# Modulated attention and pooling block with gated residual output, eight cores

A Trainium2 kernel in raw Bass for eight cores, and a series of changes to it. Each change is traced through the code, then its result is given.

Each core handles two batch items; `work` lists two context tiles and then `NT` latent tiles of 128 rows per item. `Tracker.emit` records every instruction with the `Buf`s it reads and writes, turns each hazard not already covered, other than PE after PE, into a wait on an engine or DMA semaphore, and `replay_engine` issues each engine's list in emission order. The prologue multiplies the conditioning vectors with staged `w_mod` blocks to get `gs` and `sh`, and the early latent tiles do the same for the gate. Each tile is loaded into an `xt` slot, normalised into `xsb`, transposed by DMA into `hT[k % 3]` and modulated. `attend` interleaves the scores, Exp and value matmuls of tile `k` with the projections of tile `k + 1`, the norm of tile `k + 2` and the output stage of the tile before, taking PSUM banks in least recently touched order.

## The inputs

The reference program's inputs, by name, type and shape, before any split over the cores:

~~~text
x: float32 [16, 4096, 1024]
c: float32 [16, 1024]
ctx: float32 [16, 256, 1024]
c_ctx: float32 [1024]
w_mod: float32 [1, 1024, 3072]
b_mod: float32 [1, 3072]
norm_pre_g: float32 [1, 1024]
norm_post_g: float32 [1, 1024]
w_in: float32 [1, 1024, 5632]
pool_w: float32 [1, 4, 128, 128]
pool_scale: float32 [1, 512]
sink: float32 [1, 16]
w_branch_a: float32 [1, 512, 1024]
w_branch_b: float32 [1, 1024, 1024]
w_out: float32 [1, 1024, 1024]
~~~

## The kernel

This version passes the check below.

~~~python
import numpy as np
from contextlib import ExitStack
import concourse.bass as bass
import concourse.mybir as mybir
from concourse.ap import AP
from concourse.bass_utils import run_bass_kernel_spmd
F32 = mybir.dt.float32
BF16 = mybir.dt.bfloat16
AF = mybir.ActivationFunctionType
ALU = mybir.AluOpType
D = 1024
NCORES = 8
BPC = 2
CTX = 256
EPS = 1e-6
HP = [0, 4, 1, 5, 2, 6, 3, 7, 8, 12, 9, 13, 10, 14, 11, 15]
POOL_WINDOWS = (2, 4, 8, 16)
ENGINES = ("pe", "act", "dve", "pool", "sp")
class Buf:
    __slots__ = ("name", "last_w", "readers", "excl", "touch")
    def __init__(self, name, excl=False):
        self.name = name
        self.last_w = None
        self.readers = []
        self.touch = 0
        self.excl = excl
class Tracker:
    def __init__(self):
        self.ops = {e: [] for e in ENGINES}
        self.count = {}
        self.known = {e: {} for e in ENGINES}
        self.snap = {}
        self.opn = 0
    def _need(self, eng, ev, waits):
        if ev is None:
            return
        key, val = ev
        if eng == "pe" and key == "pe":
            return
        if self.known[eng].get(key, 0) >= val:
            return
        if val > self.count.get(key, 0):
            raise RuntimeError(f"pending event {ev} needed by {eng}")
        waits[key] = max(waits.get(key, 0), val)
    def _apply_waits(self, eng, waits):
        kn = self.known[eng]
        for key, val in waits.items():
            if kn.get(key, 0) < val:
                kn[key] = val
            sn = self.snap.get((key, val))
            if sn:
                for k2, v2 in sn.items():
                    if kn.get(k2, 0) < v2:
                        kn[k2] = v2
    def emit(self, eng, fn, reads=(), writes=(), inc=True, dma_sem=None):
        waits = {}
        self.opn += 1
        for b in reads:
            b.touch = self.opn
        for b in writes:
            b.touch = self.opn
        for b in reads:
            self._need(eng, b.last_w, waits)
            if b.excl:
                for r in b.readers:
                    if r[0] != eng:
                        self._need(eng, r, waits)
        for b in writes:
            self._need(eng, b.last_w, waits)
            for r in b.readers:
                self._need(eng, r, waits)
        self._apply_waits(eng, waits)
        if dma_sem is not None:
            self.count[dma_sem] = self.count.get(dma_sem, 0) + 16
            ev = (dma_sem, self.count[dma_sem])
            incspec = (dma_sem, 16)
        elif inc:
            self.count[eng] = self.count.get(eng, 0) + 1
            ev = (eng, self.count[eng])
            incspec = (eng, 1)
        else:
            ev = (eng, self.count.get(eng, 0) + 1)
            incspec = None
        self.snap[ev] = dict(self.known[eng])
        for b in reads:
            b.readers.append(ev)
        for b in writes:
            b.last_w = ev
            b.readers = []
        self.ops[eng].append((sorted(waits.items()), fn, incspec))
        return ev
    def barrier(self):
        allv = dict(self.count)
        for eng in ENGINES:
            waits = {}
            for key, val in allv.items():
                if val > 0 and self.known[eng].get(key, 0) < val:
                    if eng == "pe" and key == "pe":
                        continue
                    waits[key] = val
            self._apply_waits(eng, waits)
            if waits:
                self.ops[eng].append((sorted(waits.items()), None, None))
    def final_wait(self, eng, keys):
        waits = {k: self.count[k] for k in keys if self.count.get(k, 0) > 0}
        self._apply_waits(eng, waits)
        self.ops[eng].append((sorted(waits.items()), None, None))
    def replay_engine(self, eng, eobj, sems):
        for waits, fn, incspec in self.ops[eng]:
            for key, val in waits:
                eobj.wait_ge(sems[key], val)
            if fn is None:
                continue
            ins = fn(eobj)
            if incspec is not None:
                ins.then_inc(sems[incspec[0]], incspec[1])
def rope_tables(L):
    nt = L // 128
    t = np.arange(L)
    row = (t // 64).astype(np.float64)
    col = (t % 64).astype(np.float64)
    freqs = 10000.0 ** (-np.arange(16, dtype=np.float64) / 16.0)
    out = np.zeros((L, 2, 2, 2, 16), np.float64)
    for a, pos in enumerate((row, col)):
        ang = (pos.astype(np.float32)[:, None] * freqs.astype(np.float32)[None, :]).astype(np.float32).astype(np.float64)
        out[:, 0, a, 0, :] = np.cos(ang)
        out[:, 0, a, 1, :] = np.cos(ang)
        out[:, 1, a, 0, :] = -np.sin(ang)
        out[:, 1, a, 1, :] = np.sin(ang)
    return out.reshape(nt, 128, 128).astype(np.float32)
def band_tables():
    ss = np.arange(128)[:, None]
    tt = np.arange(128)[None, :]
    eye = (ss == tt).astype(np.float64)
    mid = np.zeros((128, 4, 128), np.float64)
    edge = np.zeros((128, 4, 4, 8), np.float64)
    for g, w in enumerate(POOL_WINDOWS):
        h = w // 2
        mid[:, g, :] = ((ss >= tt - h) & (ss < tt + h)) / w - eye
        lo = np.maximum(tt - h, 0)
        edge[:, g, 0, :] = (((ss >= lo) & (ss < tt + h)) / (tt + h - lo) - eye)[:, 0:8]
        hi = np.minimum(tt + h, 128)
        edge[:, g, 1, :] = (((ss >= tt - h) & (ss < hi)) / (hi - (tt - h)) - eye)[:, 120:128]
        edge[:, g, 2, :] = (((ss - 128 >= tt - h) & (ss - 128 < tt + h)) / w)[:, 0:8]
        edge[:, g, 3, :] = (((ss + 128 >= tt - h) & (ss + 128 < tt + h)) / w)[:, 120:128]
    return np.concatenate([mid.reshape(128, 512), edge.reshape(128, 128)], axis=1).astype(np.float32)
def build_program(L, STOP=0):
    NT = L // 128
    nc = bass.Bass("TRN2", target_bir_lowering=False)
    def din(name, shape):
        return nc.dram_tensor(name, list(shape), F32, kind="ExternalInput").ap()
    x_d = din("x", [BPC, L, D])
    ctx_d = din("ctx", [BPC, CTX, D])
    cT_d = din("cT", [128, 32])
    wall_d = din("w_all", [16, 128, 4096])
    poolw_d = din("pool_w", [128, 512])
    wmod_d = din("w_mod", [6, 128, 4096])
    cst_d = din("cst", [128, 44])
    pscale_d = din("pool_scale", [1, 512])
    sink_d = din("sink", [1, 16])
    rope_d = din("rope", [NT, 128, 128])
    band_d = din("band", [128, 640])
    y_d = nc.dram_tensor("y", [BPC, L, D], F32, kind="ExternalOutput").ap()
    ggs_d = nc.dram_tensor("gg_scr", [BPC, D], F32, kind="ExternalOutput").ap()
    tr = Tracker()
    E = tr.emit
    es = ExitStack()
    semkeys = list(ENGINES)
    def pstep(t):
        return t[:].ap[0][0]
    def view(t, off, dims):
        a = t[:]
        return AP(a.tensor, a.offset + off, [[a.ap[0][0], 128]] + [list(d) for d in dims])
    def pview(t, p0, pn, off, dims):
        a = t[p0:p0 + pn]
        return AP(a.tensor, a.offset + off, [[a.ap[0][0], pn]] + [list(d) for d in dims])
    with es:
        def sb(name, shape, dt, stack=es):
            return stack.enter_context(nc.sbuf_tensor("s_" + name, list(shape), dt))
        W = sb("W", [128, 11, 8, 512], BF16)
        Wa = sb("Wa", [128, 4, D], BF16)
        Wb = sb("Wb", [128, 2, 8, 512], BF16)
        Wo = sb("Wo", [128, 2, 8, 512], BF16)
        band = sb("band", [128, 640], BF16)
        mh = sb("mh", [128, 1], F32)
        gs = sb("gs", [128, 32], F32)
        sh = sb("sh", [128, 32], F32)
        gg = sb("gg", [128, D], F32)
        esink = sb("esink", [128, 16], F32)
        kTc = sb("kTc", [128, 2, CTX], BF16)
        vc = sb("vc", [128, 2, 4, 66], BF16)
        NPB = 8
        pball = es.enter_context(nc.psum_tensor("pball", [128, NPB * 512], F32))
        pbuf = [Buf(f"pb{i}", excl=True) for i in range(NPB)]
        busy = set()
        def claim(js):
            tr.opn += 1
            for j in js:
                pbuf[j].touch = tr.opn
        def next_bank():
            j = min((q for q in range(NPB) if q not in busy), key=lambda q: pbuf[q].touch)
            claim([j])
            return pball[:, j * 512:(j + 1) * 512], pbuf[j]
        def next_pair():
            j = min((q for q in range(NPB - 1) if not busy & {q, q + 1}), key=lambda q: max(pbuf[q].touch, pbuf[q + 1].touch))
            claim([j, j + 1])
            return j, [pbuf[j], pbuf[j + 1]]
        def hold_pair():
            j, bufs = next_pair()
            busy.update((j, j + 1))
            return j, bufs
        def release(j):
            busy.difference_update((j, j + 1))
        def pbv(j, off, dims):
            return view(pball, j * 512 + off, dims)
        B = {}
        def bf(name):
            if name not in B:
                B[name] = Buf(name)
            return B[name]
        dma_sems = []
        def dsem(name):
            if name not in dma_sems:
                dma_sems.append(name)
            return name
        E("pool", lambda e: e.memset(mh[:], -0.5), writes=[bf("mh")])
        def ld(dst_ap, src_ap, bname):
            s_ = dsem("d_" + bname)
            E("sp", lambda e: e.dma_start(out=dst_ap, in_=src_ap), writes=[bf(bname)], dma_sem=s_)
        NX = 4
        NR = 3
        NPT = 6
        xs_ = [sb(f"xt{i}", [128, D], F32) for i in range(NX)]
        ropet = [sb(f"ropet{i}", [128, 128], F32) for i in range(2)]
        xsb = sb("xsb", [128, D], BF16)
        hT = [sb(f"hT{i}", [128, 8, 128], BF16) for i in range(3)]
        qrot = sb("qrot", [128, D], BF16)
        yb = sb("yb", [128, D], BF16)
        krot = sb("krot", [128, 256], BF16)
        rt1 = sb("rt1", [128, 512], F32)
        rt2 = sb("rt2", [128, 512], F32)
        qT = sb("qT", [128, 8, 128], BF16)
        kT = [sb(f"kT{i}", [128, 2, 128], BF16) for i in range(NR)]
        Vr = [sb(f"Vr{i}", [128, 4, 66], BF16) for i in range(NR)]
        xa = [sb(f"xa{i}", [128, 512], BF16) for i in range(NR)]
        Gb = sb("Gb", [128, D], BF16)
        Gbr = sb("Gbr", [128, 512], F32)
        Ga = sb("Ga", [128, 512], BF16)
        Tm = sb("Tm", [128, 4, 512], BF16)
        PT = [sb(f"PT{i}", [128, 2, 512], BF16) for i in range(NPT)]
        pooled = sb("pooled", [128, 512], BF16)
        ybT = sb("ybT", [128, 8, 128], BF16)
        mgT = sb("mgT", [128, 8, 128], BF16)
        mu = sb("mu", [128, 512], F32)
        mv = sb("mv", [128, 512], F32)
        small = sb("small", [128, 64], F32)
        def as32(t, off, dims):
            a = t[:].bitcast(F32)
            return AP(a.tensor, a.offset + off, [[a.ap[0][0], 128]] + [list(d) for d in dims])
        PRE = [bf("mu")]
        cT, th, sc, mT, cst, ggT, sinkb = (view(mu, o, [[1, n]]) for o, n in ((0, 32), (32, 32), (64, 32), (96, 32), (128, 44), (192, 32), (224, 16)))
        bmodT, gpreT, gpostT, sel = (lambda d, o=o, st=st: view(mu, 128 + o, d) for o, st in ((0, 0), (24, 0), (32, 0), (40, 0)))
        mgb = [bf("mgT0"), bf("mgT1")]
        def pre(eng, fn, reads=(), writes=(), **kw):
            return E(eng, fn, reads=list(reads) + PRE, writes=writes, **kw)
        pre("sp", lambda e: e.dma_start(out=cst, in_=cst_d), writes=[bf("cst")], dma_sem=dsem("d_cst"))
        pre("sp", lambda e: e.dma_start(out=cT, in_=cT_d), writes=[bf("cT")], dma_sem=dsem("d_cT"))
        E("pool", lambda e: e.memset(as32(mgT, 0, [[1, 512]]), 0.0), writes=mgb)
        wst = [(Wb, 0, [bf("Wb0"), bf("Wb1")]), (Wo, 0, [bf("Wo0"), bf("Wo1")]), (W, 14336, [bf("W7"), bf("W8")]), (W, 18432, [bf("W9"), bf("W10")])]
        def load_wmod(blk):
            t, o, bufs = wst[blk % 4]
            E("sp", lambda e: e.dma_start(out=as32(t, o, [[1, 4096]]), in_=wmod_d[blk]), writes=bufs, dma_sem=dsem(f"d_wst{blk % 4}"))
        def wload(idx, dst, names, after=()):
            E("pool", lambda e: e.dma_start(out=dst, in_=wall_d[idx]), reads=[bf(n) for n in after], writes=[bf(n) for n in names],
              dma_sem=dsem(f"w{idx}"))
        def wmod_block(blk):
            t, o, bufs = wst[blk % 4]
            pb, pbb = next_bank()
            for k in range(8):
                p0 = 64 * (k % 2)
                E("pe", lambda e, k=k, p0=p0: e.matmul(out=pb[p0:p0 + 64, :], lhsT=as32(mgT, k * 64, [[1, 64]]), rhs=as32(t, o + k * 512, [[1, 512]]),
                                                       start=(k < 2), stop=(k >= 6)),
                  reads=bufs + mgb, writes=[pbb], inc=(k == 7))
            mt, mtb = (mv, bf("mv")) if blk % 2 or blk > 3 else (Gbr, bf("Gbr"))
            E("dve", lambda e: e.tensor_copy(out=mt[:], in_=pb), reads=[pbb], writes=[mtb])
            ps, psb = next_bank()
            for cc in range(4):
                pre("pe", lambda e, cc=cc: e.matmul(out=ps[:, cc * 4:cc * 4 + 4], lhsT=mt[:, cc * 128:(cc + 1) * 128], rhs=sel([[1, 4]]), start=True, stop=True),
                    reads=[mtb, bf("cst")], writes=[psb], inc=(cc == 3))
            pv3 = AP(ps.tensor, ps.offset, [ps.ap[0], [4, 4], [1, 4]])
            bm = AP(mu[:].tensor, mu[:].offset + 128 + blk * 4, [[mu[:].ap[0][0], 128], [1, 4], [0, 4]])
            half = blk % 2
            if blk < 2:
                pre("dve", lambda e: e.tensor_tensor(out=view(sh, half * 16, [[4, 4], [1, 4]]), in0=pv3, in1=bm, op=ALU.add),
                    reads=[psb, bf("cst")], writes=[bf(f"sh{half}")])
                return
            pre("dve", lambda e: e.tensor_tensor(out=view(mu, 96 + half * 16, [[4, 4], [1, 4]]), in0=pv3, in1=bm, op=ALU.add),
                reads=[psb, bf("cst")], writes=[bf(f"mT{half}")])
            if blk < 4:
                g_ = view(gs, half * 16, [[4, 4], [1, 4]])
                pre("dve", lambda e: e.scalar_tensor_tensor(out=g_, in0=view(mu, 96 + half * 16, [[4, 4], [1, 4]]), scalar=1.0,
                                                            in1=view(mu, 128 + 24 + half * 4, [[1, 4], [0, 4]]), op0=ALU.add, op1=ALU.mult),
                    reads=[bf(f"mT{half}"), bf("cst")], writes=[bf(f"gs{half}")])
                pre("dve", lambda e: e.tensor_scalar_mul(out=g_, in0=g_, scalar1=32.0), reads=[bf(f"gs{half}")], writes=[bf(f"gs{half}")])
                return
            pre("dve", lambda e: e.scalar_tensor_tensor(out=view(mu, 192 + half * 16, [[4, 4], [1, 4]]), in0=view(mu, 96 + half * 16, [[4, 4], [1, 4]]), scalar=32.0,
                                                        in1=view(mu, 128 + 32 + half * 4, [[1, 4], [0, 4]]), op0=ALU.mult, op1=ALU.mult),
                reads=[bf(f"mT{half}"), bf("cst")], writes=[bf(f"ggT{half}")])
        def store_gate():
            for j in range(BPC):
                pre("sp", lambda e, j=j: e.dma_start(out=ggs_d[j].rearrange("(c p) -> p c", p=128), in_=view(mu, 192 + j, [[4, 8]]), allow_slow_non_contiguous=True),
                    reads=[bf("ggT0"), bf("ggT1")], writes=[bf(f"ggs{j}")], dma_sem=dsem(f"d_ggs{j}"))
        def load_gate(b):
            E("sp", lambda e: e.dma_start(out=gg[:], in_=ggs_d[b:b + 1, :].partition_broadcast(128)),
              reads=[bf(f"ggs{b}")], writes=[bf("gg")], dma_sem=dsem("d_gg"))
        def fold():
            E("dve", lambda e: e.tensor_tensor(out=pooled[:], in0=as32(yb, 0, [[1, 512]]), in1=as32(ybT, 0, [[1, 512]]), op=ALU.mult),
              reads=[bf("yb0"), bf("yb1"), bf("ybT0"), bf("ybT1")], writes=[bf("pooled")])
            for k in range(8):
                pb, pbb = next_bank()
                for g in range(4):
                    E("pe", lambda e, k=k, g=g, pb=pb: e.matmul(out=pb[:, g * 128:(g + 1) * 128], lhsT=view(Wo, g * 1024 + k * 128, [[1, 128]]),
                                                         rhs=pooled[:, g * 128:(g + 1) * 128], start=True, stop=True),
                      reads=[bf("Wo0"), bf("pooled")], writes=[pbb], inc=(g == 3))
                if k % 2:
                    E("dve", lambda e, k=k, pb=pb: e.tensor_copy(out=W[:, 3, k, :], in_=pb), reads=[pbb], writes=[bf("W3")])
                else:
                    E("act", lambda e, k=k, pb=pb: e.activation(out=W[:, 3, k, :], in_=pb, func=AF.Copy), reads=[pbb], writes=[bf("W3")])
        for i in range(NR):
            E("pool", lambda e, i=i: e.memset(Vr[i][:, :, 64:66], 1.0), writes=[bf(f"Vr{i}")])
        E("pool", lambda e: e.memset(vc[:, :, :, 64:66], 1.0), writes=[bf("vc")])
        c_eps1 = float(D * EPS)
        c_eps2 = float(D * 16.0 * EPS)
        work = []
        for b in range(BPC):
            for t in range(2):
                work.append(("ctx", b, t))
            for i in range(NT):
                work.append(("lat", b, i))
        NW = len(work)
        loaded = set()
        def issue_load(k):
            if k >= NW or k in loaded:
                return
            loaded.add(k)
            kind, b, i = work[k]
            slot = k % NX
            src = ctx_d if kind == "ctx" else x_d
            E("sp", lambda e: e.dma_start(out=xs_[slot][:], in_=src[b, i * 128:(i + 1) * 128, :]),
              writes=[bf(f"xt{slot}")], dma_sem=dsem(f"d_x{slot}"))
            if kind == "lat":
                E("sp", lambda e: e.dma_start(out=ropet[k % 2][:], in_=rope_d[i]), writes=[bf(f"ropet{k % 2}")],
                  dma_sem=dsem(f"d_rope{k % 2}"))
        def norm_stat(k):
            if k >= NW:
                return
            xt = xs_[k % NX]
            xb = bf(f"xt{k % NX}")
            E("act", lambda e: e.activation(out=xsb[:], in_=xt[:], func=AF.Square, accum_out=small[:, 0:1]),
              reads=[xb], writes=[bf("xsb"), bf("ss")])
            E("dve", lambda e: e.tensor_scalar_add(out=small[:, 1:2], in0=small[:, 0:1], scalar1=c_eps1), reads=[bf("ss")], writes=[bf("ssb")])
            E("pool", lambda e: e.tensor_tensor(out=small[:, 2:3], in0=small[:, 1:2], in1=mh[:], op=ALU.pow),
              reads=[bf("ssb"), bf("mh")], writes=[bf("rstd")])
        def norm_scale(k):
            if k >= NW:
                return
            xt = xs_[k % NX]
            E("act", lambda e: e.activation(out=xsb[:], in_=xt[:], func=AF.Copy, scale=small[:, 2:3]),
              reads=[bf(f"xt{k % NX}"), bf("rstd")], writes=[bf("xsb")])
        def turn(name, out, src, reads, writes):
            E("sp", lambda e: e.dma_start_transpose(out=out, in_=src), reads=reads, writes=writes, dma_sem=dsem("t_" + name))
        def norm_T(k):
            if k >= NW:
                return
            h3 = k % 3
            turn(f"x{h3}", hT[h3][:], xsb[:], [bf("xsb")], [bf(f"hT{h3}_{c}") for c in range(8)])
        def modulate(k):
            if k >= NW:
                return
            h3 = k % 3
            j = 2 if work[k][0] == "ctx" else work[k][1]
            for c in range(8):
                E("dve", lambda e, c=c: e.tensor_scalar(out=hT[h3][:, c, :], in0=hT[h3][:, c, :],
                                                        scalar1=gs[:, c * 4 + j:c * 4 + j + 1], scalar2=sh[:, c * 4 + j:c * 4 + j + 1],
                                                        op0=ALU.mult, op1=ALU.add),
                  reads=[bf(f"hT{h3}_{c}"), bf(f"gs{c // 4}"), bf(f"sh{c // 4}")], writes=[bf(f"hT{h3}_{c}")])
        def proj_tok(k, nb):
            pb, pbb = next_bank()
            h3 = k % 3
            for c in range(8):
                E("pe", lambda e, c=c: e.matmul(out=pb, lhsT=hT[h3][:, c, :], rhs=W[:, nb, c, :],
                                                start=(c == 0), stop=(c == 7)),
                  reads=[bf(f"hT{h3}_{c}"), bf(f"W{nb}")], writes=[pbb], inc=(c == 7))
            return pb, pbb
        def rope(pb, pbb, nheads, rslot, out_t, out_off, out_buf):
            n = nheads * 64
            rb = bf(f"ropet{rslot % 2}")
            cc = view(ropet[rslot % 2], 0, [[0, nheads], [1, 64]])
            po = pb.offset
            E("dve", lambda e: e.tensor_tensor(out=view(rt1, 0, [[64, nheads], [1, 64]]), in0=AP(pb.tensor, po, [pb.ap[0], [64, nheads], [1, 64]]), in1=cc, op=ALU.mult),
              reads=[pbb, rb], writes=[bf("rt1")])
            for a in range(2):
                E("dve", lambda e, a=a: e.tensor_tensor(out=view(rt2, 32 * a, [[64, nheads], [16, 2], [1, 16]]),
                                                        in0=AP(pb.tensor, po + 32 * a + 16, [pb.ap[0], [64, nheads], [-16, 2], [1, 16]]),
                                                        in1=view(ropet[rslot % 2], 64 + 32 * a, [[0, nheads], [16, 2], [1, 16]]), op=ALU.mult),
                  reads=[pbb, rb], writes=[bf(f"rt2_{a}")])
            E("pool", lambda e: e.tensor_tensor(out=out_t[:, out_off:out_off + n], in0=rt1[:, 0:n], in1=rt2[:, 0:n], op=ALU.add),
              reads=[bf("rt1"), bf("rt2_0"), bf("rt2_1")], writes=[out_buf])
        def v_copy(pb, pbb, dst, dbuf):
            E("act", lambda e: e.activation(out=dst, in_=AP(pb.tensor, pb.offset + 256, [pb.ap[0], [64, 4], [1, 64]]), func=AF.Copy),
              reads=[pbb], writes=[dbuf])
        def do_kv(k):
            ring = k % NR
            pb, pbb = proj_tok(k, 0)
            rope(pb, pbb, 4, k, krot, 0, bf("krot"))
            v_copy(pb, pbb, Vr[ring][:, :, 0:64], bf(f"Vr{ring}"))
        def do_kT(k):
            ring = k % NR
            turn(f"k{ring}", kT[ring][:], krot[:], [bf("krot")], [bf(f"kT{ring}")])
        def do_xa(k):
            ring = k % NR
            pb, pbb = proj_tok(k, 3)
            E("act", lambda e: e.activation(out=xa[ring][:], in_=pb, func=AF.Copy), reads=[pbb], writes=[bf(f"xa{ring}")])
        def do_q(k, nb):
            pb, pbb = proj_tok(k, 1 + nb)
            rope(pb, pbb, 8, k, qrot, nb * 512, bf(f"qrot{nb}"))
        def do_qT(k, nb):
            turn(f"q{nb}", qT[:, nb * 4:nb * 4 + 4, :], qrot[:, nb * 512:(nb + 1) * 512], [bf(f"qrot{nb}")], [bf(f"qT{nb}")])
        def stage_ctx(k):
            t = work[k][2]
            pb, pbb = proj_tok(k, 0)
            E("act", lambda e: e.activation(out=krot[:], in_=AP(pb.tensor, pb.offset, [pb.ap[0], [1, 256]]), func=AF.Copy), reads=[pbb], writes=[bf("krot")])
            v_copy(pb, pbb, vc[:, t, :, 0:64], bf("vc"))
            turn("kc", kTc[:, :, t * 128:(t + 1) * 128], krot[:], [bf("krot")], [bf("kTc")])
        pt_next = [0]
        late_out = []
        def attend(k):
            _, b, i = work[k]
            ring, rprev, rnext = k % NR, (k - 1) % NR, (k + 1) % NR
            slot = k % NX
            h3 = k % 3
            nk = k + 1 if i < NT - 1 else None
            blocks = {"self": (kT[ring], bf(f"kT{ring}"), 0, 128, Vr[ring], bf(f"Vr{ring}"), 0, None)}
            if i > 0:
                blocks["prev"] = (kT[rprev], bf(f"kT{rprev}"), 0, 128, Vr[rprev], bf(f"Vr{rprev}"), 0, 1)
            if i < NT - 1:
                blocks["next"] = (kT[rnext], bf(f"kT{rnext}"), 0, 128, Vr[rnext], bf(f"Vr{rnext}"), 0, -1)
            for t in range(2):
                blocks[f"c{t}"] = (kTc, bf("kTc"), t * 128, CTX, vc, bf("vc"), t * 264, None)
            held = {0: {}, 1: {}}
            def qk(*which):
                todo = [(p, name) for p, name in which if name in blocks]
                got = []
                for p, name in todo:
                    kt, kb, koff, kpitch, _, _, _, _ = blocks[name]
                    j, bufs = next_pair()
                    got.append((j, bufs))
                    for par in range(2):
                        rhs_q = pview(qT, 64 * par, 64, p * 512, [[128, 4], [1, 128]])
                        lk = pview(kt, 64 * par, 64, p * kpitch + koff, [[1, 128]])
                        E("pe", lambda e, j=j, par=par, rhs_q=rhs_q, lk=lk: e.matmul(out=pbv(j, par * 512, [[1, 512]]), lhsT=lk, rhs=rhs_q, start=True, stop=True),
                          reads=[kb, bf(f"qT{p}")], writes=[bufs[par]], inc=(par == 1))
                for (p, name), (j, bufs) in zip(todo, got):
                    tri = blocks[name][7]
                    s = pt_next[0] % NPT
                    pt_next[0] += 1
                    held[p][name] = s
                    E("act", lambda e, s=s, j=j: e.activation(out=view(PT[s], 0, [[1, 1024]]), in_=pbv(j, 0, [[1, 1024]]), func=AF.Exp, scale=0.125),
                      reads=bufs, writes=[bf(f"PT{s}")])
                    if tri is not None:
                        E("pool", lambda e, s=s, tri=tri: e.affine_select(out=view(PT[s], 0, [[128, 8], [1, 128]]), in_=view(PT[s], 0, [[128, 8], [1, 128]]),
                                                                         pattern=[[0, 8], [-tri, 128]], compare_op=ALU.is_ge, fill=0.0, base=0,
                                                                         channel_multiplier=tri),
                          reads=[bf(f"PT{s}")], writes=[bf(f"PT{s}")])
            def pv(p):
                j, bufs = hold_pair()
                names = list(held[p])
                for par in range(2):
                    for r in range(4):
                        for ti, name in enumerate(names):
                            _, _, _, _, vt, vb, voff, _ = blocks[name]
                            s = held[p][name]
                            last = ti == len(names) - 1
                            E("pe", lambda e, par=par, r=r, ti=ti, s=s, vt=vt, voff=voff, last=last: e.matmul(
                                out=pbv(j, par * 512 + r * 128, [[1, 65]]), lhsT=PT[s][:, par, r * 128:(r + 1) * 128],
                                rhs=view(vt, voff + (2 * p + par) * 66, [[1, 65]]), start=(ti == 0), stop=last),
                              reads=[bf(f"PT{s}"), vb], writes=[bufs[par]], inc=(r == 3 and last))
                d0 = 8 + 16 * p
                den = view(small, d0, [[4, 2], [1, 4]])
                E("dve", lambda e: e.tensor_tensor(out=den, in0=pbv(j, 64, [[512, 2], [128, 4]]),
                                                   in1=view(esink, 8 * p, [[1, 2], [2, 4]]), op=ALU.add),
                  reads=bufs + [bf("esink")], writes=[bf(f"den{p}")])
                E("dve", lambda e: e.reciprocal(out=small[:, d0 + 8:d0 + 16], in_=small[:, d0:d0 + 8]), reads=[bf(f"den{p}")], writes=[bf(f"rec{p}")])
                E("pool", lambda e: e.tensor_tensor(out=view(Gbr, 0, [[256, 2], [64, 4], [1, 64]]), in0=view(Gb, p * 512, [[64, 2], [128, 4], [1, 64]]),
                                                    in1=view(small, d0 + 8, [[4, 2], [1, 4], [0, 64]]), op=ALU.mult),
                  reads=[bf(f"Gb{p}"), bf(f"rec{p}")], writes=[bf("Gbr")])
                def fin():
                    release(j)
                    E("dve", lambda e: e.tensor_tensor(out=view(yb, p * 512, [[64, 2], [128, 4], [1, 64]]), in0=pbv(j, 0, [[512, 2], [128, 4], [1, 64]]),
                                                       in1=view(Gbr, 0, [[256, 2], [64, 4], [1, 64]]), op=ALU.mult),
                      reads=bufs + [bf("Gbr")], writes=[bf(f"yb{p}")])
                return fin
            def feat_group(blk):
                pb, pbb = next_bank()
                for c4 in range(4):
                    for c in range(8):
                        E("pe", lambda e, c4=c4, c=c: e.matmul(
                            out=pb[:, c4 * 128:(c4 + 1) * 128], lhsT=W[:, blk, c, c4 * 128:(c4 + 1) * 128], rhs=hT[h3][:, c, :],
                            start=(c == 0), stop=(c == 7)),
                          reads=[bf(f"hT{h3}_{c}"), bf(f"W{blk}")], writes=[pbb], inc=(c == 7 and c4 == 3))
                return pb, pbb
            def silu_gate(pb, pbb, dst, dbuf):
                E("act", lambda e: e.activation(out=dst, in_=pb, func=AF.Tanh, scale=0.5), reads=[pbb], writes=[dbuf])
                E("dve", lambda e: e.scalar_tensor_tensor(out=dst, in0=dst, scalar=1.0, in1=pb, op0=ALU.add, op1=ALU.mult),
                  reads=[dbuf, pbb], writes=[dbuf])
            def do_gb(nb):
                pb, pbb = proj_tok(k, 4 + nb)
                silu_gate(pb, pbb, Gb[:, nb * 512:(nb + 1) * 512], bf(f"Gb{nb}"))
            def do_ga():
                pb, pbb = feat_group(6)
                silu_gate(pb, pbb, Ga[:], bf("Ga"))
            def do_gm(half, rd):
                pb, pbb = feat_group(7 + half + 2 * rd)
                t = half * 2 + rd
                E("act", lambda e: e.activation(out=Tm[:, t, :], in_=pb, func=AF.Tanh, scale=0.5), reads=[pbb], writes=[bf(f"Tm{t}")])
            def do_pool1():
                pb, pbb = next_bank()
                for g in range(4):
                    def mm(rs, c0, c1, boff, start, stop, g=g):
                        E("pe", lambda e: e.matmul(out=pb[:, g * 128 + c0:g * 128 + c1], lhsT=xa[rs][:, g * 128:(g + 1) * 128],
                                                   rhs=band[:, boff:boff + c1 - c0], start=start, stop=stop),
                          reads=[bf(f"xa{rs}"), bf("band")], writes=[pbb], inc=(g == 3 and rs == (rnext if i < NT - 1 else rprev)))
                    mid, edge = g * 128, 512 + g * 32
                    if i == 0:
                        mm(ring, 0, 8, edge, True, True)
                        mm(ring, 8, 128, mid + 8, True, False)
                    elif i == NT - 1:
                        mm(ring, 120, 128, edge + 8, True, True)
                        mm(ring, 0, 120, mid, True, False)
                    else:
                        mm(ring, 0, 128, mid, True, False)
                    if i > 0:
                        mm(rprev, 0, 8, edge + 16, False, i == NT - 1)
                    if i < NT - 1:
                        mm(rnext, 120, 128, edge + 24, False, True)
                E("dve", lambda e: e.tensor_tensor(out=pooled[:], in0=pb, in1=Ga[:], op=ALU.mult),
                  reads=[pbb, bf("Ga")], writes=[bf("pooled")])
            def do_A(rd):
                pa, pab = next_bank()
                for c4 in range(4):
                    cd = rd * 4 + c4
                    for c in range(4):
                        E("pe", lambda e, c4=c4, cd=cd, c=c: e.matmul(out=pa[:, c4 * 128:(c4 + 1) * 128], lhsT=Wa[:, c, cd * 128:(cd + 1) * 128],
                                                                     rhs=pooled[:, c * 128:(c + 1) * 128], start=(c == 0), stop=(c == 3)),
                          reads=[bf("pooled"), bf("Wa")], writes=[pab], inc=(c == 3 and c4 == 3))
                first = [bf(n) for n in ("cst", "ggT0", "ggT1", "mT0", "mT1")] if b == 0 and i == 0 else []
                E("dve", lambda e: e.scalar_tensor_tensor(out=mu[:], in0=Tm[:, rd, :], scalar=1.0, in1=pa, op0=ALU.add, op1=ALU.mult),
                  reads=[bf(f"Tm{rd}"), pab], writes=[bf("mu")] + first)
            def do_B(rd):
                pbk, pbkb = next_bank()
                for c4 in range(4):
                    cd = rd * 4 + c4
                    for c in range(8):
                        E("pe", lambda e, c4=c4, cd=cd, c=c: e.matmul(out=pbk[:, c4 * 128:(c4 + 1) * 128], lhsT=Wb[:, rd, c, c4 * 128:(c4 + 1) * 128],
                                                                     rhs=ybT[:, c, :], start=(c == 0), stop=(c == 7)),
                          reads=[bf(f"ybT{c // 4}"), bf(f"Wb{rd}")], writes=[pbkb], inc=(c == 7 and c4 == 3))
                E("dve", lambda e: e.scalar_tensor_tensor(out=mv[:], in0=Tm[:, 2 + rd, :], scalar=1.0, in1=pbk, op0=ALU.add, op1=ALU.mult),
                  reads=[bf(f"Tm{2 + rd}"), pbkb], writes=[bf("mv")])
                E("pool", lambda e: e.tensor_tensor(out=view(mgT, rd * 512, [[1, 512]]), in0=mu[:], in1=mv[:], op=ALU.add),
                  reads=[bf("mu"), bf("mv")], writes=[bf(f"mgT{rd}")])
            def do_ybT(p):
                turn(f"y{p}", ybT[:, p * 4:p * 4 + 4, :], yb[:, p * 512:(p + 1) * 512], [bf(f"yb{p}")], [bf(f"ybT{p}")])
            def do_out():
                j, bufs = hold_pair()
                for kh in range(2):
                    for nb in range(2):
                        for c in range(4 * kh, 4 * kh + 4):
                            E("pe", lambda e, nb=nb, c=c: e.matmul(out=pbv(j, nb * 512, [[1, 512]]), lhsT=mgT[:, c, :], rhs=Wo[:, nb, c, :],
                                                                   start=(c == 0), stop=(c == 7)),
                              reads=[bf(f"mgT{c // 4}"), bf(f"Wo{nb}")], writes=[bufs[nb]], inc=(c == 7))
                E("act", lambda e: e.activation(out=xsb[:], in_=pbv(j, 0, [[1, 1024]]), func=AF.Square, accum_out=small[:, 3:4]),
                  reads=bufs, writes=[bf("xsb"), bf("ss2")])
                E("dve", lambda e: e.tensor_scalar_add(out=small[:, 5:6], in0=small[:, 3:4], scalar1=c_eps2), reads=[bf("ss2")], writes=[bf("ss2s")])
                E("pool", lambda e: e.tensor_tensor(out=small[:, 6:7], in0=small[:, 5:6], in1=mh[:], op=ALU.pow),
                  reads=[bf("ss2s"), bf("mh")], writes=[bf("r2")])
                def fin():
                    release(j)
                    for nb in range(2):
                        sc_, scb = (mv, bf("mv")) if nb else (Gbr, bf("Gbr"))
                        E("dve", lambda e, nb=nb, sc_=sc_: e.scalar_tensor_tensor(out=sc_[:], in0=pbv(j, nb * 512, [[1, 512]]), scalar=small[:, 6:7],
                                                                                 in1=gg[:, nb * 512:(nb + 1) * 512], op0=ALU.mult, op1=ALU.mult),
                          reads=[bufs[nb], bf("r2"), bf("gg")], writes=[scb])
                        E("pool", lambda e, nb=nb, sc_=sc_: e.tensor_tensor(out=xs_[slot][:, nb * 512:(nb + 1) * 512], in0=xs_[slot][:, nb * 512:(nb + 1) * 512],
                                                                           in1=sc_[:], op=ALU.add),
                          reads=[scb, bf(f"xt{slot}")], writes=[bf(f"xt{slot}")])
                    E("sp", lambda e: e.dma_start(out=y_d[b, i * 128:(i + 1) * 128, :], in_=xs_[slot][:]), reads=[bf(f"xt{slot}")],
                      writes=[bf(f"xt{slot}")], dma_sem=dsem(f"d_y{slot}"))
                return fin
            prior = late_out.pop() if late_out else None
            fin = None
            early = b == 0 and i < 2
            def AB(rd):
                if prior:
                    prior[0](rd)
                    prior[1](rd)
            issue_load(k + 2)
            qk((0, "self"), (0, "c0"))
            if not early:
                AB(0)
            if nk is not None:
                do_kv(nk)
                do_kT(nk)
            qk((0, "c1"), (0, "prev"))
            if not early:
                AB(1)
            if nk is not None:
                do_q(nk, 0)
            if prior and not early:
                fin = prior[2]()
            qk((0, "next"), (1, "self"))
            if nk is not None:
                do_q(nk, 1)
            do_gb(0)
            if early and i == 0:
                wload(9, W[:, 9], ["W9"])
                wload(10, W[:, 10], ["W10"])
                load_wmod(4)
                load_wmod(5)
            if fin is not None:
                fin()
            if nk is not None:
                do_qT(nk, 0)
                do_xa(nk)
            fin0 = pv(0)
            qk((1, "prev"), (1, "c0"))
            do_gb(1)
            fin0()
            if not early or i == 0:
                do_ybT(0)
            qk((1, "c1"), (1, "next"))
            if nk is not None:
                do_qT(nk, 1)
            do_ga()
            if early and i == 0:
                wload(11, Wa[:], ["Wa"])
            if early and i == 1:
                wmod_block(4)
                wload(12, Wb[:, 0], ["Wb0"])
                wload(13, Wb[:, 1], ["Wb1"])
                wmod_block(5)
                wload(14, Wo[:, 0], ["Wo0"])
                wload(15, Wo[:, 1], ["Wo1"])
                norm(k + 2)
                store_gate()
                load_gate(0)
                modulate(k + 2)
                fin1 = pv(1)
                fin1()
                AB(0)
                AB(1)
                do_ybT(0)
                do_ybT(1)
                do_pool1()
                do_gm(0, 0)
                do_gm(1, 0)
                fin = prior[2]()
                do_gm(0, 1)
                do_gm(1, 1)
                fin()
            else:
                do_pool1()
                do_gm(0, 0)
                norm_stat(k + 2)
                fin1 = pv(1)
                do_gm(1, 0)
                fin1()
                do_ybT(1)
                norm_scale(k + 2)
                norm_T(k + 2)
                do_gm(0, 1)
                do_gm(1, 1)
                modulate(k + 2)
            late_out.append((do_A, do_B, do_out))
            if nk is None:
                prior = late_out.pop()
                AB(0)
                AB(1)
                prior[2]()()
        def norm(k):
            norm_stat(k)
            norm_scale(k)
            norm_T(k)
        load_wmod(0)
        load_wmod(1)
        for kk in range(3):
            issue_load(kk)
        load_wmod(2)
        load_wmod(3)
        issue_load(3)
        pre("sp", lambda e: e.dma_start(out=sinkb, in_=sink_d.partition_broadcast(128)), writes=[bf("sinkb")], dma_sem=dsem("d_sink"))
        E("sp", lambda e: e.dma_start(out=as32(yb, 0, [[1, 512]]), in_=poolw_d), writes=[bf("yb0"), bf("yb1")], dma_sem=dsem("d_poolw"))
        E("sp", lambda e: e.dma_start(out=as32(ybT, 0, [[1, 512]]), in_=pscale_d.partition_broadcast(128)), writes=[bf("ybT0"), bf("ybT1")], dma_sem=dsem("d_pscl"))
        pre("act", lambda e: e.activation(out=th, in_=cT, func=AF.Tanh, scale=0.5), reads=[bf("cT")], writes=[bf("th")])
        pre("dve", lambda e: e.scalar_tensor_tensor(out=sc, in0=th, scalar=1.0, in1=cT, op0=ALU.add, op1=ALU.mult),
            reads=[bf("th"), bf("cT")], writes=[bf("sc")])
        pre("dve", lambda e: e.tensor_scalar_mul(out=as32(mgT, 0, [[64, 8], [1, 4]]), in0=view(mu, 64, [[4, 8], [1, 4]]), scalar1=0.5),
            reads=[bf("sc")], writes=mgb)
        pre("act", lambda e: e.activation(out=esink[:], in_=sinkb, func=AF.Exp), reads=[bf("sinkb")], writes=[bf("esink")])
        wmod_block(0)
        wmod_block(1)
        for kk in range(3):
            norm(kk)
        wload(0, W[:, 0], ["W0"], after=["W9"])
        norm_stat(3)
        norm_scale(3)
        wload(1, W[:, 1], ["W1"])
        wload(2, W[:, 2], ["W2"])
        wmod_block(2)
        wmod_block(3)
        wload(3, Wo[:, 0], ["Wo0"])
        E("pool", lambda e: e.dma_start(out=band[:], in_=band_d), writes=[bf("band")], dma_sem=dsem("d_band"))
        for kk in range(3):
            modulate(kk)
        for k in range(NW):
            kind, b, i = work[k]
            if kind == "ctx":
                issue_load(k + 2)
                if i == 0 and b > 0:
                    load_gate(b)
                stage_ctx(k)
                if k == 0:
                    norm_T(3)
                if b > 0:
                    norm(k + 2)
                    modulate(k + 2)
                continue
            if i == 0:
                do_kv(k)
                do_kT(k)
                if k == 2:
                    wload(4, W[:, 4], ["W4"])
                do_q(k, 0)
                if k == 2:
                    wload(5, W[:, 5], ["W5"])
                do_q(k, 1)
                if k == 2:
                    wload(6, W[:, 6], ["W6"])
                    fold()
                    modulate(3)
                    wload(7, W[:, 7], ["W7"])
                    wload(8, W[:, 8], ["W8"])
                do_xa(k)
                do_qT(k, 0)
                do_qT(k, 1)
            attend(k)
        tr.final_wait("sp", [k for k in dma_sems if k.startswith("d_y")])
        print("sbuf remaining", nc.sbuf_bytes_remaining, {e: len(tr.ops[e]) for e in ENGINES})
        sems = {}
        for k in list(ENGINES) + dma_sems:
            sems[k] = es.enter_context(nc.semaphore(k))
        with nc.Block() as block:
            @block.sync
            def _(e):
                tr.replay_engine("sp", e, sems)
            @block.scalar
            def _(e):
                tr.replay_engine("act", e, sems)
            @block.vector
            def _(e):
                tr.replay_engine("dve", e, sems)
            @block.gpsimd
            def _(e):
                tr.replay_engine("pool", e, sems)
            @block.tensor
            def _(e):
                tr.replay_engine("pe", e, sems)
    return nc
def _prep_shared(w_mod, b_mod, norm_pre_g, norm_post_g, w_in, pool_w, pool_scale, sink, w_branch_a, w_branch_b, w_out, L):
    f = lambda a: np.ascontiguousarray(np.asarray(a, dtype=np.float32))
    w_in = f(w_in)[0]
    hp = np.array(HP)
    colperm = (hp[:, None] * 64 + np.arange(64)[None, :]).reshape(-1)
    xa_c = w_in[:, 0:512]
    ga_c = w_in[:, 512:1024]
    q_c = w_in[:, 1024:2048][:, colperm]
    k_c = w_in[:, 2048:2304]
    v_c = w_in[:, 2304:2560]
    gb_c = w_in[:, 2560:3584][:, colperm]
    gm_c = w_in[:, 3584:5632]
    blk = lambda m: np.ascontiguousarray(m.reshape(-1, 128, m.shape[1]).transpose(1, 0, 2).reshape(128, 4096))
    half = lambda m, n: blk(m[:, n * 512:(n + 1) * 512])
    b_mod = f(b_mod)[0]
    wb = f(w_branch_b)[0][colperm, :]
    wo = f(w_out)[0]
    wm = f(w_mod)[0]
    w_all = [blk(np.concatenate([k_c, v_c], axis=1)), half(q_c, 0), half(q_c, 1), blk(np.ascontiguousarray(xa_c.T)),
             half(gb_c, 0), half(gb_c, 1), blk(ga_c), half(gm_c, 0), half(gm_c, 2), half(gm_c, 1), half(gm_c, 3),
             blk(f(w_branch_a)[0]), half(wb, 0), half(wb, 1), half(wo, 0), half(wo, 1)]
    sel = (np.arange(128)[:, None] % 64 == np.arange(4)[None, :]).astype(np.float32)
    shared = {
        "w_all": np.stack(w_all),
        "pool_w": f(f(pool_w)[0].transpose(1, 0, 2).reshape(128, 512)),
        "w_mod": np.stack([half(wm, n) for n in range(6)]),
        "cst": f(np.concatenate([b_mod.reshape(24, 128).T, f(norm_pre_g)[0].reshape(8, 128).T, f(norm_post_g)[0].reshape(8, 128).T, sel], axis=1)),
        "pool_scale": f(f(pool_scale)[0].reshape(1, 512)),
        "sink": f(f(sink)[0][hp].reshape(1, 16)),
        "rope": rope_tables(L),
        "band": band_tables(),
    }
    return shared
_PROGRAMS = {}
def kernel_impl(x, c, ctx, c_ctx, w_mod, b_mod, norm_pre_g, norm_post_g, w_in, pool_w, pool_scale,
                sink, w_branch_a, w_branch_b, w_out):
    x = np.asarray(x, dtype=np.float32)
    c = np.asarray(c, dtype=np.float32)
    ctx = np.asarray(ctx, dtype=np.float32)
    c_ctx = np.asarray(c_ctx, dtype=np.float32)
    Bn, L, _ = x.shape
    assert Bn == NCORES * BPC
    shared = _prep_shared(w_mod, b_mod, norm_pre_g, norm_post_g, w_in, pool_w, pool_scale, sink,
                          w_branch_a, w_branch_b, w_out, L)
    in_maps = []
    for core in range(NCORES):
        bs = slice(core * BPC, (core + 1) * BPC)
        c3 = np.zeros((4, D), np.float32)
        c3[0:BPC] = c[bs]
        c3[2] = c_ctx
        cT = np.ascontiguousarray(c3.reshape(4, 8, 128).transpose(2, 1, 0).reshape(128, 32))
        m = dict(shared)
        m["x"] = np.ascontiguousarray(x[bs])
        m["ctx"] = np.ascontiguousarray(ctx[bs])
        m["cT"] = cT
        in_maps.append(m)
    if L not in _PROGRAMS:
        _PROGRAMS[L] = build_program(L)
    nc = _PROGRAMS[L]
    res = run_bass_kernel_spmd(nc, in_maps, core_ids=list(range(NCORES)))
    out = np.concatenate([np.asarray(r["y"], dtype=np.float32) for r in res.results], axis=0)
    return out
def kernel(**inputs):
    return kernel_impl(**inputs)
~~~

## The check

Each version is built for the chip and then run in the instruction-level simulator with its race detector on. The run must end, and the outputs must be finite and agree with the reference within bounds. A version can fail by a data race (a PSUM bank conflict among them), a semaphore race, a deadlock, NaN or inf, wrong values, a read of memory that it has not written, or a refusal by the build. The simulator fills memory that was never written with NaN and refuses most reads of bytes that still belong to an earlier tile.

## Change 1, to the kernel above

~~~diff
--- before.py
+++ after.py
@@ -278,7 +278,7 @@
             pb, pbb = next_bank()
             for k in range(8):
                 p0 = 64 * (k % 2)
-                E("pe", lambda e, k=k, p0=p0: e.matmul(out=pb[p0:p0 + 64, :], lhsT=as32(mgT, k * 64, [[1, 64]]), rhs=as32(t, o + k * 512, [[1, 512]]),
+                E("pe", lambda e, k=k, p0=p0: e.matmul(out=pb[p0:p0 + 64, :], lhsT=as32(mgT, k * 64, [[1, 64]]), rhs=as32(t, k * 512, [[1, 512]]),
                                                        start=(k < 2), stop=(k >= 6)),
                   reads=bufs + mgb, writes=[pbb], inc=(k == 7))
             mt, mtb = (mv, bf("mv")) if blk % 2 or blk > 3 else (Gbr, bf("Gbr"))
@@ -650,9 +650,11 @@
                 wmod_block(5)
                 wload(14, Wo[:, 0], ["Wo0"])
                 wload(15, Wo[:, 1], ["Wo1"])
-                norm(k + 2)
                 store_gate()
                 load_gate(0)
+                norm_stat(k + 2)
+                norm_scale(k + 2)
+                norm_T(k + 2)
                 modulate(k + 2)
                 fin1 = pv(1)
                 fin1()
@@ -661,12 +663,11 @@
                 do_ybT(0)
                 do_ybT(1)
                 do_pool1()
+                prior[2]()()
                 do_gm(0, 0)
                 do_gm(1, 0)
-                fin = prior[2]()
                 do_gm(0, 1)
                 do_gm(1, 1)
-                fin()
             else:
                 do_pool1()
                 do_gm(0, 0)
@@ -690,13 +691,11 @@
             norm_stat(k)
             norm_scale(k)
             norm_T(k)
+        issue_load(0)
         load_wmod(0)
+        issue_load(1)
         load_wmod(1)
-        for kk in range(3):
-            issue_load(kk)
-        load_wmod(2)
-        load_wmod(3)
-        issue_load(3)
+        issue_load(2)
         pre("sp", lambda e: e.dma_start(out=sinkb, in_=sink_d.partition_broadcast(128)), writes=[bf("sinkb")], dma_sem=dsem("d_sink"))
         E("sp", lambda e: e.dma_start(out=as32(yb, 0, [[1, 512]]), in_=poolw_d), writes=[bf("yb0"), bf("yb1")], dma_sem=dsem("d_poolw"))
         E("sp", lambda e: e.dma_start(out=as32(ybT, 0, [[1, 512]]), in_=pscale_d.partition_broadcast(128)), writes=[bf("ybT0"), bf("ybT1")], dma_sem=dsem("d_pscl"))
@@ -706,13 +705,14 @@
         pre("dve", lambda e: e.tensor_scalar_mul(out=as32(mgT, 0, [[64, 8], [1, 4]]), in0=view(mu, 64, [[4, 8], [1, 4]]), scalar1=0.5),
             reads=[bf("sc")], writes=mgb)
         pre("act", lambda e: e.activation(out=esink[:], in_=sinkb, func=AF.Exp), reads=[bf("sinkb")], writes=[bf("esink")])
-        wmod_block(0)
-        wmod_block(1)
         for kk in range(3):
             norm(kk)
-        wload(0, W[:, 0], ["W0"], after=["W9"])
-        norm_stat(3)
-        norm_scale(3)
+        wmod_block(0)
+        load_wmod(2)
+        wmod_block(1)
+        load_wmod(3)
+        issue_load(3)
+        wload(0, W[:, 0], ["W0"], after=["Wb0"])
         wload(1, W[:, 1], ["W1"])
         wload(2, W[:, 2], ["W2"])
         wmod_block(2)
@@ -728,9 +728,7 @@
                 if i == 0 and b > 0:
                     load_gate(b)
                 stage_ctx(k)
-                if k == 0:
-                    norm_T(3)
-                if b > 0:
+                if k:
                     norm(k + 2)
                     modulate(k + 2)
                 continue
@@ -746,7 +744,6 @@
                 if k == 2:
                     wload(6, W[:, 6], ["W6"])
                     fold()
-                    modulate(3)
                     wload(7, W[:, 7], ["W7"])
                     wload(8, W[:, 8], ["W8"])
                 do_xa(k)
~~~

The change drops the offset `o` from the `rhs` read in `wmod_block`, moves tile 3's load and norm later and its modulate earlier, reorders the prologue and gates `wload(0)` on `Wb0`. Two things are to be checked: whether `wmod_block` reads, for every block, the bytes that `load_wmod` staged for it, and whether `hT[0]` is refilled for tile 3 only after `stage_ctx(0)` has read it.

`wst` puts blocks 0 and 1 at offset 0 of `Wb` and `Wo`, block 2 in `W` at fp32 element 14336 and block 3 at 18432. One `W[:, n]` is 8 × 512 = 4096 bf16, or 2048 fp32, so 14336 is `W[:, 7]` and 18432 is `W[:, 9]`. `load_wmod` still writes at `o`, but `wmod_block(2)` now reads fp32 elements 0 to 4095 of `W`, which are `W[:, 0]` and `W[:, 1]`.

The first half of those bytes is the target of `wload(0, W[:, 0], ["W0"], after=["Wb0"])`, a Pool DMA emitted before `wmod_block(2)` that adds 16 to `w0`. The matmul declares `reads=bufs + mgb`, that is `W7`, `W8` and the two `mgT` halves. Its waits therefore cover the staging load and leave out `w0`.

The second place holds: `norm(3)` is emitted after `stage_ctx(1)`, and its transpose into `hT[0]` comes after the PE event of `stage_ctx(0)`. Block 2's first matmul, however, reads `W[:, 0]` with nothing ordering it after the DMA that fills it.

Verdict: it fails with a data race.

Result: the version failed with a data race.

~~~text
RaceCondition: Single-core race (core 0)
READ(s_W) without proper synchronization with prior op WRITE(s_W) that updates w0 to 16, but this READ only waited on w0 >= 0. The prior op is SDMA packets on SWDGE queue 0 (qPoolDynamic) engines 0,1,2,3,4,5,6,7,8,9,10,11,12,13,14,15 (#0 on engine 0).
Prior Instruction I-8547 :  PL DMACopy out=[dt.bfloat16@s_W_set:[[45056, 128], [1, 4096]]] in=[dt.float32@w_all_set:[[4096, 128], [1, 4096]]] queue=qPoolDynamic mode=Copy oob_is_err=True cce_op=AluOpType.bypass single_packet=False ant_dge_precooked=False  update:S[w0]+=16
Current Instruction I-10645 :  PE Matmult out=[dt.float32@pball_set+2048:[[4096, 64], [1, 512]]] in=[dt.float32@s_W_set:[[22528, 128], [1, 512]], dt.float32@s_mgT_set:[[512, 128], [1, 64]]] start_tensor_calc=True stop_tensor_calc=False tile_size=(128, 64) tile_position=(0, 0) 
~~~

## Change 2, to the kernel above

~~~diff
--- before.py
+++ after.py
@@ -266,19 +266,19 @@
         pre("sp", lambda e: e.dma_start(out=cst, in_=cst_d), writes=[bf("cst")], dma_sem=dsem("d_cst"))
         pre("sp", lambda e: e.dma_start(out=cT, in_=cT_d), writes=[bf("cT")], dma_sem=dsem("d_cT"))
         E("pool", lambda e: e.memset(as32(mgT, 0, [[1, 512]]), 0.0), writes=mgb)
-        wst = [(Wb, 0, [bf("Wb0"), bf("Wb1")]), (Wo, 0, [bf("Wo0"), bf("Wo1")]), (W, 14336, [bf("W7"), bf("W8")]), (W, 18432, [bf("W9"), bf("W10")])]
+        wst = [(Wb, [bf("Wb0"), bf("Wb1")]), (Wo, [bf("Wo0"), bf("Wo1")])]
         def load_wmod(blk):
-            t, o, bufs = wst[blk % 4]
-            E("sp", lambda e: e.dma_start(out=as32(t, o, [[1, 4096]]), in_=wmod_d[blk]), writes=bufs, dma_sem=dsem(f"d_wst{blk % 4}"))
+            t, bufs = wst[blk % 2]
+            E("sp", lambda e: e.dma_start(out=as32(t, 0, [[1, 4096]]), in_=wmod_d[blk]), writes=bufs, dma_sem=dsem(f"d_wst{blk % 2}"))
         def wload(idx, dst, names, after=()):
             E("pool", lambda e: e.dma_start(out=dst, in_=wall_d[idx]), reads=[bf(n) for n in after], writes=[bf(n) for n in names],
               dma_sem=dsem(f"w{idx}"))
         def wmod_block(blk):
-            t, o, bufs = wst[blk % 4]
+            t, bufs = wst[blk % 2]
             pb, pbb = next_bank()
             for k in range(8):
                 p0 = 64 * (k % 2)
-                E("pe", lambda e, k=k, p0=p0: e.matmul(out=pb[p0:p0 + 64, :], lhsT=as32(mgT, k * 64, [[1, 64]]), rhs=as32(t, o + k * 512, [[1, 512]]),
+                E("pe", lambda e, k=k, p0=p0: e.matmul(out=pb[p0:p0 + 64, :], lhsT=as32(mgT, k * 64, [[1, 64]]), rhs=as32(t, k * 512, [[1, 512]]),
                                                        start=(k < 2), stop=(k >= 6)),
                   reads=bufs + mgb, writes=[pbb], inc=(k == 7))
             mt, mtb = (mv, bf("mv")) if blk % 2 or blk > 3 else (Gbr, bf("Gbr"))
@@ -692,11 +692,8 @@
             norm_T(k)
         load_wmod(0)
         load_wmod(1)
-        for kk in range(3):
+        for kk in range(4):
             issue_load(kk)
-        load_wmod(2)
-        load_wmod(3)
-        issue_load(3)
         pre("sp", lambda e: e.dma_start(out=sinkb, in_=sink_d.partition_broadcast(128)), writes=[bf("sinkb")], dma_sem=dsem("d_sink"))
         E("sp", lambda e: e.dma_start(out=as32(yb, 0, [[1, 512]]), in_=poolw_d), writes=[bf("yb0"), bf("yb1")], dma_sem=dsem("d_poolw"))
         E("sp", lambda e: e.dma_start(out=as32(ybT, 0, [[1, 512]]), in_=pscale_d.partition_broadcast(128)), writes=[bf("ybT0"), bf("ybT1")], dma_sem=dsem("d_pscl"))
@@ -707,12 +704,14 @@
             reads=[bf("sc")], writes=mgb)
         pre("act", lambda e: e.activation(out=esink[:], in_=sinkb, func=AF.Exp), reads=[bf("sinkb")], writes=[bf("esink")])
         wmod_block(0)
+        load_wmod(2)
         wmod_block(1)
         for kk in range(3):
             norm(kk)
-        wload(0, W[:, 0], ["W0"], after=["W9"])
+        load_wmod(3)
         norm_stat(3)
         norm_scale(3)
+        wload(0, W[:, 0], ["W0"], after=["Wb0"])
         wload(1, W[:, 1], ["W1"])
         wload(2, W[:, 2], ["W2"])
         wmod_block(2)
~~~

The change stages the `w_mod` blocks in `Wb` and `Wo` alone, delays the loads of blocks 2 and 3, and gates `wload(0)` on `Wb0` instead of `W9`. Two things are to be checked: whether each `load_wmod` overwrites its staging tile only after the earlier block's matmuls have read it, and whether the wait of `wload(0)` on `Wb0` can always be satisfied.

`load_wmod(2)` writes `Wb0` and `Wb1`, whose readers are the eight matmuls of `wmod_block(0)`. All eight carry the PE event of the one with `inc=(k == 7)`, and the Trainium skill's page "TensorE: Matmul & The Clock Gate" states that matmuls complete in program order, so SP waits for all of them. `load_wmod(3)` waits on block 1's reads of `Wo`, `load_wmod(4)` on block 2's reads of `Wb`, and `load_wmod(5)` on block 3's reads of `Wo1` and on `fold`'s reads of `Wo0`. Every overwrite follows its readers.

`wload(0, W[:, 0], ["W0"], after=["Wb0"])` waits for `d_wst0` at 32: 16 from block 0 and 16 from block 2. Block 2's load needs block 0's matmuls; those need block 0's load, Pool's memset of `mgT` and DVE's scaling into it, all emitted earlier.

`_need` raises on an event not yet counted, so each wait points backwards in emission order, and every engine replays in that order. The wait is met and no circle can close.

Verdict: it passes the check.

Result: the version passed the check.

## Change 3, on top of change 2

~~~diff
--- before.py
+++ after.py
@@ -650,9 +650,11 @@
                 wmod_block(5)
                 wload(14, Wo[:, 0], ["Wo0"])
                 wload(15, Wo[:, 1], ["Wo1"])
-                norm(k + 2)
                 store_gate()
                 load_gate(0)
+                norm_stat(k + 2)
+                norm_scale(k + 2)
+                norm_T(k + 2)
                 modulate(k + 2)
                 fin1 = pv(1)
                 fin1()
@@ -661,12 +663,11 @@
                 do_ybT(0)
                 do_ybT(1)
                 do_pool1()
+                prior[2]()()
                 do_gm(0, 0)
                 do_gm(1, 0)
-                fin = prior[2]()
                 do_gm(0, 1)
                 do_gm(1, 1)
-                fin()
             else:
                 do_pool1()
                 do_gm(0, 0)
@@ -690,10 +691,11 @@
             norm_stat(k)
             norm_scale(k)
             norm_T(k)
+        issue_load(0)
         load_wmod(0)
+        issue_load(1)
         load_wmod(1)
-        for kk in range(4):
-            issue_load(kk)
+        issue_load(2)
         pre("sp", lambda e: e.dma_start(out=sinkb, in_=sink_d.partition_broadcast(128)), writes=[bf("sinkb")], dma_sem=dsem("d_sink"))
         E("sp", lambda e: e.dma_start(out=as32(yb, 0, [[1, 512]]), in_=poolw_d), writes=[bf("yb0"), bf("yb1")], dma_sem=dsem("d_poolw"))
         E("sp", lambda e: e.dma_start(out=as32(ybT, 0, [[1, 512]]), in_=pscale_d.partition_broadcast(128)), writes=[bf("ybT0"), bf("ybT1")], dma_sem=dsem("d_pscl"))
@@ -703,14 +705,13 @@
         pre("dve", lambda e: e.tensor_scalar_mul(out=as32(mgT, 0, [[64, 8], [1, 4]]), in0=view(mu, 64, [[4, 8], [1, 4]]), scalar1=0.5),
             reads=[bf("sc")], writes=mgb)
         pre("act", lambda e: e.activation(out=esink[:], in_=sinkb, func=AF.Exp), reads=[bf("sinkb")], writes=[bf("esink")])
+        for kk in range(3):
+            norm(kk)
         wmod_block(0)
         load_wmod(2)
         wmod_block(1)
-        for kk in range(3):
-            norm(kk)
         load_wmod(3)
-        norm_stat(3)
-        norm_scale(3)
+        issue_load(3)
         wload(0, W[:, 0], ["W0"], after=["Wb0"])
         wload(1, W[:, 1], ["W1"])
         wload(2, W[:, 2], ["W2"])
@@ -727,20 +728,14 @@
                 if i == 0 and b > 0:
                     load_gate(b)
                 stage_ctx(k)
-                if k == 0:
-                    norm_T(3)
-                if b > 0:
+                if k:
                     norm(k + 2)
                     modulate(k + 2)
                 continue
             if i == 0:
                 do_kv(k)
                 do_kT(k)
-                if k == 2:
-                    wload(4, W[:, 4], ["W4"])
                 do_q(k, 0)
-                if k == 2:
-                    wload(5, W[:, 5], ["W5"])
                 do_q(k, 1)
                 if k == 2:
                     wload(6, W[:, 6], ["W6"])
~~~

The change reorders the prologue and the early branch of `attend`, runs norm and modulate for tile 3 after `stage_ctx(1)`, and deletes the calls `wload(4)` and `wload(5)`. Two things are to be checked: whether `hT[0]` is modulated exactly once for tile 3, and whether `W[:, 4]` and `W[:, 5]` hold their weights before `do_gb` reads them.

After `stage_ctx(1)` the test `if k:` runs `norm(3)` and `modulate(3)` on `hT[3 % 3]`, which is `hT[0]`. The block under `if k == 2:` still calls `modulate(3)` after `fold()`. Each call multiplies by `gs`, which carries `scalar1=32.0` to undo the 1/32 in `rstd`, so the second leaves tile 3 some 32 times too large. `attend(2)` then projects it in `do_kv(3)`, and `qk((0, "next"), (1, "self"))` pairs these keys with tile 2's ordinary queries. The Exp subtracts no maximum: a scaled score of 2.8 becomes 90, past fp32's 88.7, and gives inf.

`W[:, 4]` and `W[:, 5]` are a second fault. The `wload` calls left on `W` fill indices 0 to 2 and 6 to 10, `fold` fills 3, and staging uses `Wb` and `Wo`, so `do_gb` reads memory never written.

In `attend(2)` the "next" Exp is emitted before `do_gb(0)`. PE still has `do_q(3, 1)` to run between those scores and `do_gb(0)`, so the overflowing Exp is likely met before `do_gb(0)` reads `W[:, 4]`.

Verdict: it produces NaN or inf.

Result: the version produced NaN or inf.

~~~text
NonfiniteError: dt.float32@pball_set+3072:[[4096, 128], [1, 1024]]_acted has 4105 nonfinite elements, 3.131866455078125%
~~~

## Change 4, on top of change 2

~~~diff
--- before.py
+++ after.py
@@ -650,9 +650,11 @@
                 wmod_block(5)
                 wload(14, Wo[:, 0], ["Wo0"])
                 wload(15, Wo[:, 1], ["Wo1"])
-                norm(k + 2)
                 store_gate()
                 load_gate(0)
+                norm_stat(k + 2)
+                norm_scale(k + 2)
+                norm_T(k + 2)
                 modulate(k + 2)
                 fin1 = pv(1)
                 fin1()
@@ -661,12 +663,11 @@
                 do_ybT(0)
                 do_ybT(1)
                 do_pool1()
+                prior[2]()()
                 do_gm(0, 0)
                 do_gm(1, 0)
-                fin = prior[2]()
                 do_gm(0, 1)
                 do_gm(1, 1)
-                fin()
             else:
                 do_pool1()
                 do_gm(0, 0)
@@ -690,10 +691,11 @@
             norm_stat(k)
             norm_scale(k)
             norm_T(k)
+        issue_load(0)
         load_wmod(0)
+        issue_load(1)
         load_wmod(1)
-        for kk in range(4):
-            issue_load(kk)
+        issue_load(2)
         pre("sp", lambda e: e.dma_start(out=sinkb, in_=sink_d.partition_broadcast(128)), writes=[bf("sinkb")], dma_sem=dsem("d_sink"))
         E("sp", lambda e: e.dma_start(out=as32(yb, 0, [[1, 512]]), in_=poolw_d), writes=[bf("yb0"), bf("yb1")], dma_sem=dsem("d_poolw"))
         E("sp", lambda e: e.dma_start(out=as32(ybT, 0, [[1, 512]]), in_=pscale_d.partition_broadcast(128)), writes=[bf("ybT0"), bf("ybT1")], dma_sem=dsem("d_pscl"))
@@ -703,14 +705,13 @@
         pre("dve", lambda e: e.tensor_scalar_mul(out=as32(mgT, 0, [[64, 8], [1, 4]]), in0=view(mu, 64, [[4, 8], [1, 4]]), scalar1=0.5),
             reads=[bf("sc")], writes=mgb)
         pre("act", lambda e: e.activation(out=esink[:], in_=sinkb, func=AF.Exp), reads=[bf("sinkb")], writes=[bf("esink")])
+        for kk in range(3):
+            norm(kk)
         wmod_block(0)
         load_wmod(2)
         wmod_block(1)
-        for kk in range(3):
-            norm(kk)
         load_wmod(3)
-        norm_stat(3)
-        norm_scale(3)
+        issue_load(3)
         wload(0, W[:, 0], ["W0"], after=["Wb0"])
         wload(1, W[:, 1], ["W1"])
         wload(2, W[:, 2], ["W2"])
@@ -727,9 +728,7 @@
                 if i == 0 and b > 0:
                     load_gate(b)
                 stage_ctx(k)
-                if k == 0:
-                    norm_T(3)
-                if b > 0:
+                if k:
                     norm(k + 2)
                     modulate(k + 2)
                 continue
@@ -745,7 +744,6 @@
                 if k == 2:
                     wload(6, W[:, 6], ["W6"])
                     fold()
-                    modulate(3)
                     wload(7, W[:, 7], ["W7"])
                     wload(8, W[:, 8], ["W8"])
                 do_xa(k)
~~~

The change moves tile 3's load and norm later and its modulate earlier, reorders the prologue, and finishes the prior tile's `do_out` before the `do_gm` calls in the early branch. Two things are to be checked: whether `hT[0]` holds tile 3, modulated exactly once, before its projections read it, and whether `gg`, `Gbr` and `mv` are correctly ordered around the moved `prior[2]()()`.

Through `if k:`, `norm(3)` and `modulate(3)` are emitted at `k = 1`, after `stage_ctx(1)`. `issue_load(3)` stands in the prologue, and the Square waits for `d_x3` at 16. The transpose writes `hT0_0` to `hT0_7`, whose readers are the eight matmuls of `stage_ctx(0)`, so it comes after their PE event. It raises `t_x0` from 16 to 32, and DVE's modulate waits for 32. The call after `fold()` is deleted, leaving one modulate; `do_kv(3)`, `do_q(3, 0)`, `do_q(3, 1)` and `do_xa(3)` in `attend(2)` wait on its DVE events.

`load_gate(0)` is emitted before `prior[2]()()`, and the inner `fin` reads `gg`, so DVE waits for `d_gg` at 16. It writes `Gbr` and `mv`. The last reader of `Gbr` is DVE's product in `fin1()`, emitted earlier; the last reader of `mv` is Pool's add in `AB(1)`, which DVE waits for.

`release(j)` changes only the choice of banks. The reads by `fin` are recorded in `pbuf`, so a later `do_gm` that gets those banks waits for them.

Verdict: it passes the check.

Result: the version passed the check.
